# A change to a kernel

A Trainium2 kernel in raw Bass. Each change is traced through the code before it is run; then its result is given, and at the end why.

## The inputs

From the reference program:

~~~python
D_MODEL = 1024
BATCH = 1
SEQ = 512
DEPTH = 1
Q_BLOCK = 128
EPS = 1e-6
MLA_HEADS = 8
MLA_Q_LORA = 384
MLA_KV_LORA = 256
MLA_NOPE = 128
MLA_ROPE = 64
MLA_V = 128
ROPE_BASE = 10000.0
DSA_HEADS = 8
DSA_HEAD_DIM = 128
IDX_HEADS = 8
IDX_DIM = 64
DSA_TOPK_MAX = 256
NSA_HEADS = 8
NSA_GROUPS = 2
NSA_HEAD_DIM = 128
CMP_STRIDE = 16
CMP_LEN = 2 * CMP_STRIDE
CMP_HIDDEN = 256
SEL_BLOCK = 64
SEL_COUNT = 16
WINDOW = 512
REL_BUCKETS = 32
REL_MAX_DIST = 128
REL_HEADS = DSA_HEADS + NSA_HEADS
MEM_LEN = 256
CROSS_HEADS = 4
CROSS_HEAD_DIM = D_MODEL // CROSS_HEADS
D_FF = 4 * D_MODEL
N_BRANCH = 3
BRANCH_WIDTH = D_MODEL
NORM_PRE_MIX, NORM_POST_MIX, NORM_PRE_CROSS, NORM_MEM, NORM_POST_CROSS, NORM_PRE_MLP, NORM_POST_MLP = 0, 1, 2, 3, 4, 5, 6
N_NORMS = 7
D_IN = sum(IN_WIDTHS)
kernel_name = 'hybrid_mla_dsa_nsa_gated_block'
_drawn_inputs = setup_inputs
def setup_inputs(seed: int = 0) -> dict:
    key = jax.random.key(seed)
    ks = jax.random.split(key, 20)
    f32 = jnp.float32
    def nrm(k, shape):
        return jax.random.normal(k, shape, f32)
    def w(k, shape, fan_in):
        return nrm(k, shape) * fan_in ** -0.5
    dk = NSA_HEAD_DIM
    return {
        'x': nrm(ks[0], (BATCH, SEQ, D_MODEL)),
        'mem': nrm(ks[1], (BATCH, MEM_LEN, D_MODEL)),
        'positions': jnp.tile(jnp.arange(SEQ, dtype=jnp.int32)[None, :], (BATCH, 1)),
        'rel_bias': 0.5 * nrm(ks[2], (REL_BUCKETS, REL_HEADS)),
        'norm_gains': 1.0 + 0.05 * nrm(ks[3], (DEPTH, N_NORMS, D_MODEL)),
        'w_in': w(ks[4], (DEPTH, D_MODEL, D_IN), D_MODEL),
        'mla_q_norm': 1.0 + 0.05 * nrm(ks[5], (DEPTH, MLA_Q_LORA)),
        'mla_kv_norm': 1.0 + 0.05 * nrm(ks[6], (DEPTH, MLA_KV_LORA)),
        'mla_w_uq': w(ks[7], (DEPTH, MLA_Q_LORA, MLA_HEADS * (MLA_NOPE + MLA_ROPE)), MLA_Q_LORA),
        'mla_w_ukv': w(ks[8], (DEPTH, MLA_KV_LORA, MLA_HEADS * (MLA_NOPE + MLA_V)), MLA_KV_LORA),
        'nsa_cmp_pos': 0.5 * nrm(ks[9], (DEPTH, 2, CMP_LEN, dk)),
        'nsa_cmp_w1': w(ks[10], (DEPTH, 2, CMP_LEN * dk, CMP_HIDDEN), CMP_LEN * dk),
        'nsa_cmp_w2': w(ks[11], (DEPTH, 2, CMP_HIDDEN, dk), CMP_HIDDEN),
        'w_branch': w(ks[12], (DEPTH, N_BRANCH, BRANCH_WIDTH, D_MODEL), BRANCH_WIDTH),
        'w_out': w(ks[13], (DEPTH, D_MODEL, D_MODEL), D_MODEL),
        'cross_wq': w(ks[14], (DEPTH, D_MODEL, D_MODEL), D_MODEL),
        'cross_wkv': w(ks[15], (DEPTH, D_MODEL, 2 * D_MODEL), D_MODEL),
        'cross_wo': w(ks[16], (DEPTH, D_MODEL, D_MODEL), D_MODEL),
        'mlp_w1': w(ks[17], (DEPTH, D_MODEL, D_FF), D_MODEL),
        'mlp_w2': w(ks[18], (DEPTH, D_FF, D_MODEL), D_FF),
    }
def setup_inputs(seed=0):
    import zlib
    import numpy as np
    out = dict(_drawn_inputs(seed))
    spreads = {}
    factors = {'mla_q_norm': 3.792, 'mla_kv_norm': 2.708}
    for name, (base, spread) in spreads.items():
        noise = np.random.default_rng([zlib.crc32(name.encode()), seed]).standard_normal(out[name].shape)
        drawn = base * np.exp(spread * noise) if base else spread * noise
        out[name] = __import__('jax').numpy.asarray(drawn.astype(out[name].dtype))
    for name, factor in factors.items():
        out[name] = (out[name] * factor).astype(out[name].dtype)
    return out
~~~

## The kernel

This version passes the check below. Parts that the changes do not touch are left out, as marked.

~~~python
from contextlib import ExitStack
import numpy as np
import concourse.bass as bass
import concourse.mybir as mybir
F32 = mybir.dt.float32
F32R = mybir.dt.float32r
I32 = mybir.dt.int32
ALU = mybir.AluOpType
ACT = mybir.ActivationFunctionType
AX = mybir.AxisListType.X
P = 128
T = 512
NT = T // P
# ... lines 14 to 54 left out
def layer(nc, a, out):
    ctx = ExitStack()
    KB = 1024
    base = -(-nc.sbuf_base // 32) * 32
    def at(name, shape, kb, dt=F32):
        return nc.alloc_sbuf_tensor_at(name, shape, dt, offset=base + int(kb * KB))
    def sem(name):
        return ctx.enter_context(nc.semaphore(name))
    with ctx:
        raw = [at(f"raw{i}", [P, KD, SW], 8 * i) for i in range(2)]
        wh = [at(f"weight_high{i}", [P, KD, SW], 16 + 8 * i, F32R) for i in range(2)]
        wl = [at(f"weight_low{i}", [P, KD, SW], 32 + 8 * i, F32R) for i in range(2)]
        hTH = at("hidden_high", [P, KD, T], 48, F32R)
        hTL = at("hidden_low", [P, KD, T], 64, F32R)
        oTH = at("branch_out_high", [P, KD, T], 80, F32R)
        oTL = at("branch_out_low", [P, KD, T], 96, F32R)
        merged = at("merged", [P, KD, T], 112)
        qT = at("qT", [P, 2, T], 128)
        kT = at("kT", [P, 2, T], 132)
        vN = at("vN", [P, NT, 2 * P], 136)
        probs = at("probs", [P, 4, UNIT], 140)
        probsT = at("probsT", [P, 3, T], 160)
        xN = at("x_rows", [P, NT, D], 96)
        latN = at("latent_rows", [P, NT, 704], 80)
# ... lines 79 to 85 stand in the diff
        strip0 = at("causal_strip", [P, T], 150)
        posI = at("positions_int", [P, T], 154, I32)
        angle = at("angle", [P, T], 156)
        turns = at("turns", [P, T], 158)
        iqT = at("index_q", [P, 4, T], 112)
        ikT = at("index_k", [P, T], 120)
        gainRow = at("gain_row", [1, D], 124)
        ones = at("ones_row", [1, P], 204.5)
        iscore = at("index_score", [P, UNIT - P], 152)
        relu = at("index_relu", [P, 2, T], 200)
        selb = at("selection_bias", [P, UNIT - P], 200)
        strips = at("bias_strips", [P, 2, 2, T], 170)
        biased = at("selection_strips", [P, 2, UNIT], 178)
        kcT = at("kcT", [P, 2, T], 178)
        vcT = at("vcT", [P, 2, T], 182)
        flat_ = at("flat", [P, 2, 32, NC], 136)
        FLAT = 32 * 2 * NC
        flatS = [at(f"flat_stacked{kv}", [P, 2 * FLAT + P - 4 * NC], 144 + 16.25 * kv, F32R) for kv in range(2)]
        hidR = at("cmp_hidden_rows", [4 * NC, 2, SW], 194)
        fold = at("fold_rows", [4 * NC, 2 * NC], 198)
        hid = at("cmp_hidden", [P, 2, 2, 2 * NC], 188)
        cmpW2 = at("cmp_w2", [P, 2, 2, P], 189)
# ... lines 108 to 167 left out
        G = [ps("dense0", [P, 2, T]), ps("dense1", [P, 2, T])]
        SS = ps("score", [P, 2, T])
        S = [SS[:, 0, :], SS[:, 1, :]]
# ... lines 171 to 206 left out
        def merge_slabs(b, after=lambda name, n: None):
# ... lines 208 to 277 left out
        def half_pieces(s, dst, src):
            step = KD // pieces_of[s]
            return [(dst[:, k:k + step, :], src[:, k:k + step, :]) for k in range(0, KD, step)]
        def split_pieces(s, dst, src):
            if s == slab_at["lat", 2]:
                return [(dst[:, :, 0:P + 32], src[:, :, 0:P + 32])]
            if s == slab_at["krik",]:
                return [(dst[:, :, 0:P], src[:, :, 0:P])]
            if slab_at["uq", 0] <= s < slab_at["uq", 0] + 8 and (s - slab_at["uq", 0]) % 2 == 0:
                d = wide(dst, 3, 384)[:, :, 0:256].rearrange("p k (h c) -> p k h c", h=2)
                e = wide(dst, 3, 384)[:, :, 256:384].rearrange("p k (x h c) -> p k x h c", x=2, h=2)
                r = wide(src, 3, 384).rearrange("p k (h c) -> p k h c", c=192)
                return [(d, r[:, :, :, 0:128]), (e[:, :, 0], r[:, :, :, 128:160]), (e[:, :, 1], r[:, :, :, 160:192])]
            if slab_at["ukv", 0] <= s < slab_at["ukv", 0] + 8 and (s - slab_at["ukv", 0]) % 2 == 0:
                return [(wide(dst, 2, 512), wide(src, 2, 512))]
            return [(dst[:, :, :], src[:, :, :])]
        product_at, takers, ready_at, used_at = {}, [], {}, {}
# ... lines 295 to 319 left out
        for p in range(4):
            product(("m1", p), "A", slab_at["uq", p])
            product(("m2", p), "V", slab_at["uq", p])
# ... lines 323 to 333 left out
        def merge_products(b, after=lambda name, n: None):
# ... lines 335 to 395 left out
            return heldL[held[s]] if s in held else wl[s % 2]
        place_free = {s: used_at[s - 2] for s in range(2, SLABS)}
        place_free[slab_at["co", 0, 0]] = ready_at["cv", 1]
        place_free[slab_at["co", 0, 1]] = used_at[slab_at["cq", 2]]
        place_free[slab_at["co", 1, 1]] = ready_at["cq", 3]
        place_free[slab_at["up", 0, 1]] = used_at[slab_at["co", 1, 0]]
        def row_bank(name, n, t):
            g = product_at[(*name, 0, 0)]
            return G[(g + (n if name == ("co",) else t // 2)) % 2][:, t % 2, :]
        def row_rank(name, n, t):
            return 4 * (t // 2) + 2 * n + t % 2 if name == ("co",) else NT * n + t
        taken_count = [takers[:i + 1].count(t) for i, t in enumerate(takers)]
        UNITS_MLA, UNITS_DSA = 8, 16
        NSA_TILES = 4 * NT + 2
        TILE_NSA = UNITS_DSA * NT
        INDEX_TILES = 3 * 8
        INDEX = [S[0], S[1], PT, OT]
        INDEX_FIRST = 6
        s_setup = sem("setup_loaded")
        s_ident = sem("ident_loaded")
        s_gain = sem("gain_row_loaded")
# ... lines 417 to 422 stand in the diff
        s_strip0 = sem("causal_strip_loaded")
        loaded = [sem("slab_loaded0"), sem("slab_loaded1")]
        high_ready = sem("slab_high_ready")
        low_ready = sem("slab_low_ready")
        product_ready = sem("product_ready")
        taken = {"A": sem("product_taken_by_act"), "V": sem("product_taken_by_dve")}
        act_step = sem("act_step")
        dve_step = sem("dve_step")
        x_scaled = sem("x_rows_scaled")
        xsum_ready = sem("x_square_sums")
        xroot_ready = sem("x_root_arg")
        root_done = sem("root_done")
        hidden_high = sem("hidden_high_ready")
        hidden_split = sem("hidden_split")
        setup_taken = sem("setup_taken")
        bias_row_ready = sem("bias_row_ready")
        scratch_written = sem("scratch_written")
        angle_ready = sem("angle_ready")
        sine_ready = sem("sine_ready")
        latsum_ready = sem("latent_square_sums")
        lat_scaled = sem("latent_scaled")
# ... lines 444 to 553 left out
        def _(pe):
            def free(g):
                if g >= 2:
                    pe.wait_ge(taken[takers[g - 2]], taken_count[g - 2])
            def slab_half(s, half):
                pe.wait_ge(low_ready, split_at[s] - pieces_of[s] + 1 + half)
# ... lines 560 to 564 left out
            def t_mode(s, dst, cols, chunks, act, wait_chunk=None, k0=0, k_all=None, w0=0):
# ... lines 566 to 568 left out
                for k in range(chunks):
# ... lines 570 to 573 left out
                    for b, c in enumerate(cols):
                        mm = blocks3(dst[b], (c(high, w0 + k), c(low, w0 + k)), (act[0][:, k0 + k, :], act[1][:, k0 + k, :]),
                                     k0 + k == 0, k0 + k == k_all - 1)
                return mm
            def n_mode(s, dst, cols, chunks, act, tiles=NT, k0=0, wait_tile=None):
                high, low = wh[s % 2], wl[s % 2]
                slab_half(s, 0)
                for t in range(tiles):
                    if wait_tile:
                        wait_tile(t)
                    for k in range(chunks):
                        if t == 0 and k and k % (KD // pieces_of[s]) == 0:
                            slab_half(s, k * pieces_of[s] // KD)
                        mm = blocks3(dst(t), (act[0][:, k0 + k, t * P:(t + 1) * P], act[1][:, k0 + k, t * P:(t + 1) * P]),
# ... lines 588 to 654 left out
            pe.wait_ge(taken["A"], taken_count[product_at["iq", 0]])
            pe.wait_ge(taken["V"], taken_count[product_at["iq", 1]])
            pe.wait_ge(setup_taken, 1)
            index_next = [0]
            def index_pair():
                for half in range(2):
                    n = index_next[0]
                    i, h = 1 + n // 8, n % 8
                    rows = slice(64 * half, 64 * half + 64)
                    if n >= 4:
                        pe.wait_ge(index_taken, n - 3)
                    pe.matmul(INDEX[n % 4][:, 0:(i + 1) * P], iqT[rows, h // 2, i * P:(i + 1) * P],
                              ikT[rows, 0:(i + 1) * P], start=True, stop=True).then_inc(index_ready, 1)
# ... lines 668 to 674 left out
            def score_tile(n, terms, cols):
                if n >= 3:
                    pe.wait_ge(score_taken, n - 2)
                for j, (q, k) in enumerate(terms):
                    mm = pe.matmul(SCORE[n % 3][:, 0:cols], q, k, start=j == 0, stop=j == len(terms) - 1)
                mm.then_inc(score_ready, 1)
            def attention(heads, m):
# ... lines 682 to 696 left out
                turns, values = [], []
                for att, parts in heads:
                    for n, (unit, probs_of, i0, rows, value) in enumerate(parts):
                        turns.append((unit, probs_of, i0, rows, m))
                        values.append((att, n == 0, n == len(parts) - 1, value, i0, rows, m))
                        m += 1
                def begin(n):
                    turn_tile(*turns[n])
                def finish():
                    for n, value in enumerate(values):
                        value_tile(*value)
                        if n + 2 < len(turns):
                            turn_tile(*turns[n + 2])
# ... lines 710 to 728 left out
                free(g)
                v = G[g % 2][:, :, :].rearrange("p b (t h c) -> p (b t) h c", h=2, c=P)
                n_mode(s, lambda t: v[:, t, :, :],
                       lambda t, k: wide(t, 2, 512)[:, k, :].rearrange("p (h c) -> p h c", c=256)[:, :, P:2 * P],
                       2, (latH[:, 3:5, :], latL[:, 3:5, :]), wait_tile=None if p else index_chunk(0, 2)).then_inc(product_ready, 1)
            for p in range(4):
                s = slab_at["uq", p]
                g = product_at["m1", p]
                free(g)
                t_mode(s, two(g), [uq_cols(0), uq_cols(128)], 3, lat, None if p else index_chunk(1, 2)).then_inc(product_ready, 1)
                g = product_at["m2", p]
                free(g)
                t_mode(s, two(g)[0:1], [uq_cols(256)], 3, lat, None if p else index_chunk(0, 3)).then_inc(product_ready, 1)
                s = slab_at["ukv", p]
                g = product_at["m3", p]
                free(g)
                if p:
                    begin, finish = mla_values(p - 1)
                t_mode(s, two(g), [lambda t, k: wide(t, 2, 512)[:, k, 0:P], lambda t, k: wide(t, 2, 512)[:, k, 256:384]],
                       2, (latH[:, 3:5, :], latL[:, 3:5, :]), ahead(begin, 2) if p else index_chunk(0, 2)).then_inc(product_ready, 1)
                if p:
# ... lines 750 to 756 stand in the diff
                if p:
                    pe.wait_ge(attended_taken, 2 * p - 1)
# ... lines 759 to 766 stand in the diff
                begin, finish = last_values
                for n in range(GROUPS):
                    g = product_at["bg", b, n]
                    free(g)
                    t_mode(slab_at["bg", b, n], two(g), both, KD, hT, None if n else ahead(begin, KD)).then_inc(product_ready, 1)
                    if n == 0:
                        pe.wait_ge(taken["A"], taken_count[product_at[value_rows]])
                        finish()
                    after("bg", n)
                    g = product_at["bp", b, n]
                    free(g)
                    t_mode(slab_at["bp", b, n], two(g), both, KD, (oTH, oTL),
                           lambda k: pe.wait_ge(attended_taken, 8 * b + k + 1)).then_inc(product_ready, 1)
                    after("bp", n)
            merge(0, mla_values(3), ("m4", 3))
            def dsa_values(p):
                return attention([(8 + 2 * p + h, causal_parts(8 + 2 * p + h, h, lambda j, h=h: vN[:, j, h * P:(h + 1) * P]))
                        for h in range(2)], 32 + 8 * p)
            def dsa_v(p):
                g = product_at["dv", p]
                free(g)
                n_mode(slab_at["dv", p], tokens_out(g), all_cols, KD, hT).then_inc(product_ready, 1)
            for p in range(4):
# ... lines 790 to 800 left out
                pe.wait_ge(taken["A"], taken_count[product_at["dq", p]])
                pe.wait_ge(taken["V"], taken_count[product_at["dk", p]])
                if p:
                    pe.wait_ge(attended_taken, 8 + 2 * p - 1)
                for h in range(2):
                    for i in range(NT):
                        score_tile((8 + 2 * p + h) * NT + i, [(qT[:, h, i * P:(i + 1) * P], kT[:, h, 0:(i + 1) * P])], (i + 1) * P)
# ... lines 808 to 841 left out
            def compress():
# ... lines 843 to 845 left out
                pe.wait_ge(taken["A"], taken_count[product_at["hidT"]])
# ... lines 847 to 879 left out
            for p in range(4):
                r = p // 2
                if p:
# ... lines 883 to 886 left out
                    pe.wait_ge(taken["A"], taken_count[product_at["vv", (p - 1) // 2]])
# ... lines 888 to 890 left out
                pe.wait_ge(taken["A"], taken_count[product_at["nq", p]])
                pe.wait_ge(taken["V"], taken_count[product_at["kk", r]])
# ... lines 893 to 895 left out
                for h in range(2):
                    for w in range(2):
                        for i in range(NT):
                            score_tile(n, [(qT[:, h, i * P:(i + 1) * P], kT[:, w, 0:(i + 1) * P])], (i + 1) * P)
                            n += 1
                if p == 0:
                    pe.wait_ge(taken["V"], taken_count[product_at["cmp"]])
                for h in range(2):
                    pe.wait_ge(score_taken, n - 2)
                    for i in range(NT):
                        mm = pe.matmul(SCORE[n % 3][:, i * 32:i * 32 + NC], qT[:, h, i * P:(i + 1) * P],
# ... lines 907 to 919 left out
            def free_tile(name, n, t):
                g = product_at[(*name, n - 1, t)] if n else product_at[(*name, 0, 0)] - 2 + t // 2
                pe.wait_ge(taken[takers[g]], taken_count[g])
            def rows_tile(s, name, n, t, act, a0, first, last):
                high, low = wide(split_high(s), 4, T), wide(split_low(s), 4, T)
                c = slice(t * P, (t + 1) * P)
# ... lines 926 to 956 left out
            def free_rows(name, half):
                g = product_at[(*name, 1, 2 * half + 1)]
                pe.wait_ge(taken["V"], taken_count[g])
# ... lines 960 to 971 left out
            for n in range(2):
                g = product_at["cv", n]
                free(g)
                for kk in range(2):
# ... lines 976 to 978 left out
                    for t in range(2):
                        c = slice(t * P, (t + 1) * P)
# ... lines 981 to 1005 left out
            def cross_score(n, i):
                if i == 0:
                    pe.wait_ge(taken["A"], taken_count[product_at["cq", n]])
# ... lines 1009 to 1013 left out
                for b in range(2):
                    mm = pe.matmul(S[m % 2][:, 0:MEM], qT[:, b, i * P:(i + 1) * P], kxT[:, 2 * n + b, :], start=b == 0, stop=b == 1)
# ... lines 1016 to 1033 left out
            def co_tile(n, kk, t):
                if kk == 0 and t < 2:
                    g = product_at["co", 0, 0] - 2 + n
                    pe.wait_ge(taken["A"], taken_count[g])
                elif kk == 0:
                    pe.wait_ge(taken["V"], taken_count[product_at["co", n, t - 2]])
# ... lines 1040 to 1057 left out
            def up_half(n, half, at_chunk=None):
                c = slice(half * 2 * P, (half + 1) * 2 * P)
                act = (hTH[:, :, c], hTL[:, :, c])
                g = product_at["up", 0, n]
                dst = [G[g % 2][:, b, c] for b in range(2)]
                pe.wait_ge(taken["V"], taken_count[product_at["co", n, NT - 1]])
                return t_mode(slab_at["up", 0, n], dst, both, KD, act, at_chunk)
# ... lines 1065 to 1072 left out
            for f in range(2):
                for n in range(0 if f else 2, 8):
                    g = product_at["up", f, n]
                    if n < 2:
                        pe.wait_ge(taken["A"], taken_count[product_at["down", 0, 1, 2 * n + 1]])
# ... lines 1078 to 1097 left out
        def _(act):
# ... lines 1099 to 1101 left out
            def copy(dst, src, scale=1.0):
                return nc.scalar.activation(dst, src, ACT.Copy, scale=scale)
            def high(s):
# ... lines 1105 to 1109 left out
                if s in halved:
                    for dst, src in half_pieces(s, split_high(s), raw[s % 2]):
                        copy(dst, src).then_inc(high_ready, 1)
                    return
                for dst, src in split_pieces(s, split_high(s), raw[s % 2]):
                    ins = copy(dst, src)
# ... lines 1116 to 1157 left out
            nc.scalar.activation(sinT[:, :], sinT[:, :], ACT.Sin)
            nc.scalar.activation(cosT[:, :], cosT[:, :], ACT.Sin).then_inc(sine_ready, 1)
# ... lines 1160 to 1225 left out
            for p in range(4):
                s = slab_at["uq", p]
                ready(("m1", p))
                copy(qT[:, :, :], bank(("m1", p))[:, :, :]).then_inc(taken["A"], 1)
                if p == 0:
                    index_relu(INDEX_FIRST + 4, INDEX_FIRST + 10)
                ready(("m2", p))
# ... lines 1233 to 1239 left out
                copy(kT[:, :, :], bank(("m3", p))[:, :, :]).then_inc(taken["A"], 1)
# ... lines 1241 to 1253 left out
            def merge(b, tiles, first_tile):
                heads = [(8 * b + 6 + h, tiles) for h in range(2)]
                turned_begin(heads, first_tile)
                for n in range(GROUPS):
# ... lines 1258 to 1260 left out
                    if n or b:
                        last = product_at["bp", b, n - 1] if n else product_at["bp", b - 1, GROUPS - 1]
                        act.wait_ge(taken["V"], taken_count[last])
# ... lines 1264 to 1279 left out
            def compress_inputs():
                for kv, (name, dst) in enumerate((("kc", kcT), ("vc", vcT))):
                    ready(name)
                    copy(dst[:, :, :], bank(name)[:, :, :]).then_inc(taken["A"], 1)
# ... lines 1284 to 1296 left out
            for p in range(4):
                ready(("dq", p))
                if p == 0:
                    act.wait_ge(taken["V"], taken_count[product_at["bp", 0, GROUPS - 1]])
                copy(qT[:, :, :], bank(("dq", p))[:, :, :], HEAD_SCALE).then_inc(taken["A"], 1)
# ... lines 1302 to 1318 left out
            def nsa_query(p):
                ready(("nq", p))
                copy(qT[:, :, :], bank(("nq", p))[:, :, :], HEAD_SCALE).then_inc(taken["A"], 1)
# ... lines 1322 to 1324 left out
            for name, i in NSA_BEGIN:
                if name == "nq":
                    act.wait_ge(taken["V"], taken_count[product_at["bp", 1, GROUPS - 1]])
# ... lines 1328 to 1445 left out
            for n in range(GROUPS):
# ... lines 1447 to 1450 left out
                copy(qT[:, :, :], bank(("cq", n))[:, :, :], CROSS_SCALE).then_inc(taken["A"], 1)
# ... lines 1452 to 1485 left out
            for f in range(2):
# ... lines 1487 to 1498 left out
                for n in range(2):
                    for kk in range(3):
                        high(slab_at["down", f, n, kk] + 2)
                    for t in range(NT):
# ... lines 1503 to 1505 left out
                        else:
                            act.wait_ge(taken["V"], taken_count[product_at["down", 1, n, t]])
# ... lines 1508 to 1512 left out
        def _(dve):
            steps = [0]
            V = nc.vector
            def link(ins):
                steps[0] += 1
                ins.then_inc(dve_step, 1)
                dve.wait_ge(dve_step, steps[0])
# ... lines 1520 to 1523 left out
            def low(s):
                if s >= SLABS:
                    return
                if s in halved:
                    halves = zip(half_pieces(s, split_low(s), raw[s % 2]), half_pieces(s, split_high(s), raw[s % 2]))
                    for n, ((dst, src), (hi, _)) in enumerate(halves):
                        dve.wait_ge(high_ready, split_at[s] - pieces_of[s] + 1 + n)
                        V.tensor_tensor(dst, src, hi.bitcast(F32), ALU.subtract).then_inc(low_ready, 1)
# ... lines 1532 to 1534 left out
                for (dst, src), (hi, _) in pieces:
                    ins = V.tensor_tensor(dst, src, hi.bitcast(F32), ALU.subtract)
                ins.then_inc(low_ready, 1)
            def rest(dst, src, hi, gain):
                return V.scalar_tensor_tensor(dst, src, gain, hi.bitcast(F32), ALU.mult, ALU.subtract)
            def root_arg(dst, src, width):
                return V.tensor_scalar(dst, src, 1.0 / width, EPS, ALU.mult, ALU.add)
# ... lines 1542 to 1544 left out
            def x_scale(t):
                dve.wait_ge(root_done, t + 1)
                link(V.reciprocal(rstat[:, t:t + 1], nstat[:, t:t + 1]))
                if t == 0:
                    dve.wait_ge(gain_spread, 1)
                V.scalar_tensor_tensor(xN[:, t, :], xN[:, t, :], rstat[:, t:t + 1], G[1][:, :, :].rearrange("p b c -> p (b c)"),
                                       ALU.mult, ALU.mult).then_inc(x_scaled, 1)
            def x_low(t):
                c = slice(t * P, (t + 1) * P)
                dve.wait_ge(hidden_high, t + 1)
                V.tensor_tensor(hTL[:, :, c], XB[t][:, :, :].rearrange("p b (k c) -> p (b k) c", c=P),
                                hTH[:, :, c].bitcast(F32), ALU.subtract).then_inc(hidden_split, 1)
# ... lines 1557 to 1560 left out
            def first_low(half):
                c = slice(half * KD // 2, (half + 1) * KD // 2)
                dve.wait_ge(high_ready, half + 1)
                V.tensor_tensor(wl[0][:, c, :], raw[0][:, c, :], wh[0][:, c, :].bitcast(F32), ALU.subtract).then_inc(low_ready, 1)
# ... lines 1565 to 1570 left out
            x_low(1)
            x_norm(3)
            x_low(2)
            x_low(3)
            low(1)
            low(slab_at["lat", 0] + 2)
            ready("setup")
            V.tensor_copy(gains, SS[:, 0, 0:61])
            V.tensor_copy(posT, SS[:, 0, 64:128])
            V.tensor_copy(biasRow[:, P:], SS[0:16, 1, :]).then_inc(setup_taken, 1)
            dve.wait_ge(s_pos, 32)
            link(V.tensor_copy(angle[:, :], posI[:, :]))
            link(V.tensor_scalar(angle[:, :], angle[:, :], turn[:, 0:1], None, ALU.mult))
            MAGIC = 1.5 * 2.0 ** 23
            C1 = 6.28125
            C2 = 2 * np.pi - C1
            PI = 3.1415925
            for dst, quarter in ((sinT, 0.0), (cosT, 0.25)):
                link(V.tensor_scalar(turns[:, :], angle[:, :], 1 / (2 * np.pi), quarter, ALU.mult, ALU.add))
                link(V.tensor_scalar(turns[:, :], turns[:, :], MAGIC, None, ALU.add))
                link(V.tensor_scalar(turns[:, :], turns[:, :], -MAGIC, -quarter, ALU.add, ALU.add))
                link(V.scalar_tensor_tensor(dst[:, :], turns[:, :], -C1, angle[:, :], ALU.mult, ALU.add))
# ... lines 1593 to 1619 stand in the diff
            root_arg(nstat[:, 0:4], stat[:, 0:4], DQ)
            root_arg(nstat[:, 4:8], stat[:, 4:8], DKV).then_inc(latsum_ready, 1)
            dve.wait_ge(sine_ready, 1)
            link(V.tensor_scalar(sinT[:, :], sinT[:, :], turn[:, 1:2], None, ALU.mult))
            rotate_key()
            low(slab_at["krik",] + 2)
            dve.wait_ge(root_done, 5)
            link(V.reciprocal(rstat[:, 0:8], nstat[:, 0:8]))
            for t in range(NT):
                V.tensor_scalar(latN[:, t, 0:DQ], latN[:, t, 0:DQ], rstat[:, t:t + 1], None, ALU.mult)
# ... lines 1630 to 1635 stand in the diff
            for i in range(3):
                dve.wait_ge(lat_high, i + 1)
                for b in range(2 if i < 2 else 1):
                    c = 2 * i + b
                    ins = rest(latL[:, c, :], bank(("latT", i))[:, b, :], latH[:, c, :], gains[:, 56 + c:57 + c])
                ins.then_inc(taken["V"], 1)
            dve.wait_ge(s_strip0, 16)
            dve.wait_ge(taken["A"], taken_count[product_at["lat", 2]])
            def iscore_of(i):
                return iscore[:, TRI[i] - P:TRI[i] - P + (i + 1) * P]
            def index_add(first, last):
                for n in range(first, last):
                    i, h = 1 + n // 8, n % 8
                    dve.wait_ge(index_taken, n + 1)
                    r = relu[:, n % 2, 0:(i + 1) * P]
                    if h == 0:
                        ins = V.tensor_scalar(iscore_of(i), r, iw[:, i, h:h + 1], None, ALU.mult)
                    else:
                        dve.wait_ge(index_added, n)
                        ins = V.scalar_tensor_tensor(iscore_of(i), r, iw[:, i, h:h + 1], iscore_of(i), ALU.mult, ALU.add)
                    ins.then_inc(index_added, 1)
                    if h == 7:
                        dve.wait_ge(index_added, n + 1)
                        d = iscore[:, TRI[i] - P + i * P:TRI[i] - P + (i + 1) * P]
                        link(V.tensor_tensor(d, d, strip0[:, T - P:], ALU.add))
            index_add(0, INDEX_FIRST + 10)
            rounds = [(i, k) for i in range(1, NT) for k in range(TOPK // 8)]
            def select(first, count):
                for i, k in rounds[first:first + count]:
                    w = iscore_of(i)
                    link(V.max(top8, w))
                    link(V.match_replace(w, top8, w, FILL))
                    if k == TOPK // 8 - 1:
                        ins = V.tensor_scalar(selb[:, TRI[i] - P:TRI[i] - P + (i + 1) * P], w, FILL, NEG,
                                              ALU.not_equal, ALU.mult)
                        ins.then_inc(selection_ready, 1)
            def softmax_in(n, slot, bias_of, scale=1.0):
                for i in range(NT):
                    cols = (i + 1) * P
                    dve.wait_ge(score_ready, n + i + 1)
                    V.tensor_tensor_reduce(out=probs[:, slot, TRI[i]:TRI[i] + cols], in0=SCORE[(n + i) % 3][:, 0:cols],
                                           in1=bias_of(i, cols), scale=scale, scalar=-3.0e38, op0=ALU.add, op1=ALU.max,
                                           accum_out=rowmax[:, 4 * slot + i:4 * slot + i + 1]).then_inc(score_taken, 1)
                dve.wait_ge(score_taken, n + NT)
                V.tensor_scalar(negmax[:, 4 * slot:4 * slot + 4], rowmax[:, 4 * slot:4 * slot + 4], -1.0, None,
                                ALU.mult).then_inc(negmax_ready, 1)
            def normalise(u, slot, gate=None):
                dve.wait_ge(exp_done, u + 1)
                r = rtotal[:, 4 * slot:4 * slot + 4]
                ins = V.reciprocal(r, total[:, 4 * slot:4 * slot + 4])
                if gate is not None:
                    link(ins)
                    ins = V.tensor_tensor(r, r, gate, ALU.mult)
                link(ins)
                for i in range(NT):
                    t = probs[:, slot, TRI[i]:TRI[i] + (i + 1) * P]
                    ins = V.tensor_scalar(t, t, rtotal[:, 4 * slot + i:4 * slot + i + 1], None, ALU.mult)
                ins.then_inc(probs_ready, 1)
            def head_low(att):
                dve.wait_ge(attended_high, att + 1)
# ... lines 1696 to 1702 stand in the diff
                if p:
                    for h in range(2):
                        head_low(2 * (p - 1) + h)
                for h in range(2):
                    softmax_in((2 * p + h) * NT, h, lambda i, cols: strip0[:, T - cols:], MLA_SCALE)
                low(s + 3)
                for h in range(2):
                    normalise(2 * p + h, h)
                select(4 * p, 4)
            def merge(b):
                for n in range(GROUPS):
                    if n == 0:
                        for h in range(2):
                            head_low(8 * b + 6 + h)
                    low(slab_at["bg", b, n] + 2)
                    if b == 0:
                        select(16 + 8 * n, 4)
                    if b == 1 and n:
                        low(slab_at["cw", *compress_step("bg", n)] + 2)
                        low(slab_at["bp", b, n] + 2)
                    if b == 2 and n:
                        merged_low(n - 1)
                    ready(("bp", b, n))
                    dve.wait_ge(taken["A"], taken_count[product_at["bg", b, n]])
                    if b:
# ... lines 1728 to 1730 left out
                        ins = V.tensor_tensor(gated[:, :, :], bank(("bp", b, n))[:, :, :], sig[:, :, :], ALU.mult)
                    else:
                        ins = V.tensor_tensor(merged[:, 2 * n:2 * n + 2, :], bank(("bp", b, n))[:, :, :], sig[:, :, :], ALU.mult)
# ... lines 1734 to 1742 left out
            def merged_low(n):
                dve.wait_ge(merged_high, n + 1)
                c = slice(2 * n, 2 * n + 2)
                V.tensor_tensor(mgL[:, c, :], merged[:, c, :], mgH[:, c, :].bitcast(F32), ALU.subtract).then_inc(merged_ready, 1)
            def compress_inputs():
# ... lines 1748 to 1750 left out
                V.tensor_tensor(fold[:, :], ident[0:4 * NC, 0:2 * NC], ident[0:4 * NC, 2 * NC:4 * NC], ALU.add)
                for kv, src in enumerate((kcT, vcT)):
                    name = ("kc", "vc")[kv]
                    dve.wait_ge(taken["A"], taken_count[product_at[name]])
                    if kv:
                        dve.wait_ge(flat_split, 1)
                    for r in range(2):
                        row = src[:, r, :]
                        window = bass.AP(row.tensor, row.offset, [row.ap[0], (1, 32), (16, NC)])
                        ins = V.tensor_tensor(flat_[:, r, :, :], window, posT[:, kv * 32:(kv + 1) * 32].unsqueeze(2).broadcast_to((P, 32, NC)), ALU.add)
# ... lines 1761 to 1764 left out
                    for r in range(2):
                        ins = V.tensor_tensor(v[:, :, (2 + r) * NC:(3 + r) * NC], flat_[:, r, :, :],
                                              v[:, :, r * NC:(r + 1) * NC].bitcast(F32), ALU.subtract)
                    ins.then_inc(flat_split, 1)
            merge(0)
            for p in range(4):
                low(slab_at["dq", p] + 2)
                ready(("dk", p))
                V.tensor_copy(kT[:, :, :], bank(("dk", p))[:, :, :]).then_inc(taken["V"], 1)
# ... lines 1774 to 1791 left out
            def nsa_key(r):
                ready(("kk", r))
                dve.wait_ge(merge_added, GROUPS)
                V.tensor_copy(kT[:, :, :], bank(("kk", r))[:, :, :]).then_inc(taken["V"], 1)
# ... lines 1796 to 1802 left out
            for p in range(4):
# ... lines 1804 to 1822 left out
                for h in range(2):
# ... lines 1824 to 1826 left out
                    V.tensor_tensor(t, SCORE[n % 3][:, 0:P].rearrange("p (t c) -> p t c", c=32)[:, :, 0:NC], late[:, :, :], ALU.add).then_inc(score_taken, 1)
                    n += 1
                    dve.wait_ge(score_taken, n)
                    link(V.tensor_reduce(m, t, AX, ALU.max))
                    link(V.tensor_scalar(m, m, -1e20, None, ALU.max))
                    V.tensor_tensor(t, t, m.unsqueeze(2).broadcast_to((P, NT, NC)), ALU.subtract).then_inc(cmpmax_ready, 1)
# ... lines 1833 to 1838 left out
                for h in range(2):
                    dve.wait_ge(cmpexp_done, 2 * p + h + 1)
                    m, s_, q = (x[:, 4 * h:4 * h + 4] for x in (maxC, totC, rC))
                    link(V.tensor_reduce(s_, probC[:, h, :, 0:NC], AX, ALU.add))
                    link(V.tensor_scalar(m, s_, 0.0, None, ALU.is_equal))
                    link(V.tensor_tensor(s_, s_, m, ALU.add))
                    link(V.reciprocal(q, s_))
                    link(V.tensor_tensor(q, q, gateN[:, :, 2 * p + h], ALU.mult))
                    t = probC[:, h, :, 0:NC]
                    V.tensor_tensor(t, t, q.unsqueeze(2).broadcast_to((P, NT, NC)), ALU.mult).then_inc(probs_ready, 1)
# ... lines 1849 to 1853 left out
            link(V.reciprocal(rstat[:, 0:2], nstat[:, 0:2]))
            for t in range(2):
                V.tensor_scalar(memN[:, t, :], memN[:, t, :], rstat[:, t:t + 1], None, ALU.mult).then_inc(mem_scaled, 1)
# ... lines 1857 to 1860 left out
            def row_evict(j, name, n, t):
                dve.wait_ge(row_squared[j], row_rank(name, n, t) + 1)
                c = slice(n * T, (n + 1) * T)
                V.tensor_tensor(yN[:, t, c], row_bank(name, n, t), gainPost[j][:, c], ALU.mult).then_inc(taken["V"], 1)
            def row_sum(j, t):
                dve.wait_ge(row_squared[j], row_rank((("wo",), ("co",), ("down", 1))[j], 1, t) + 1)
                q = rowSquares[j]
                V.tensor_tensor(rowRoot[j][:, t:t + 1], q[:, t:t + 1], q[:, 4 + t:5 + t], ALU.add).then_inc(row_summed[j], 1)
            def row_residual(j, t):
                dve.wait_ge(row_rooted[j], t + 1)
                link(V.reciprocal(rowRstd[j][:, t:t + 1], rowRoot[j][:, t:t + 1]))
                V.scalar_tensor_tensor(XN[:, t, :], yN[:, t, :], rowRstd[j][:, t:t + 1], XN[:, t, :],
                                       ALU.mult, ALU.add).then_inc(resid_ready[j], 1)
            def hidden_row(j, t):
                dve.wait_ge(pre_rooted[j], t + 1)
                link(V.reciprocal(preRstd[j][:, t:t + 1], preRoot[j][:, t:t + 1]))
                V.scalar_tensor_tensor(yN[:, t, :], XN[:, t, :], preRstd[j][:, t:t + 1], gainPre[j][:, :],
                                       ALU.mult, ALU.mult).then_inc(hrow_ready[j], 1)
            def hidden_tile_low(j, t):
                c = slice(t * P, (t + 1) * P)
                dve.wait_ge(hhigh[j], t + 1)
                V.tensor_tensor(hTL[:, :, c], (W, SS)[t % 2][:, :, :].rearrange("p b (k c) -> p (b k) c", c=P),
                                hTH[:, :, c].bitcast(F32), ALU.subtract).then_inc(hlow[j], 1)
# ... lines 1884 to 1920 left out
            def cross_low(n):
                for b in range(2):
                    c = 2 * n + b
                    dve.wait_ge(catt_high, c + 1)
                    V.tensor_tensor(coL[:, c, :], (OT, S[1])[b][:, :], coH[:, c, :].bitcast(F32), ALU.subtract).then_inc(catt_taken, 1)
            def cross_probs(n):
# ... lines 1927 to 1931 left out
                link(V.reciprocal(rtotal[:, 0:4], total[:, 0:4]))
                for i in range(NT):
                    ins = V.tensor_scalar(probX[:, i, :], probX[:, i, :], rtotal[:, i:i + 1], None, ALU.mult)
# ... lines 1935 to 1971 left out
            def up_low(n):
                dve.wait_ge(up_high, n + 1)
                c = slice(2 * (n % 8), 2 * (n % 8) + 2)
                V.tensor_tensor(h1L[:, c, :], h1[:, n % 2, :, :], h1H[:, c, :].bitcast(F32), ALU.subtract).then_inc(up_ready, 1)
            for f in range(2):
# ... lines 1977 to 1981 left out
                for n in range(2):
                    for kk in range(3):
                        low(slab_at["down", f, n, kk] + 2)
                    if f:
                        for t in range(NT):
                            ready(("down", 1, n, t))
                            y = yN[:, t, n * T:(n + 1) * T]
                            dve.wait_ge(taken["A"], taken_count[product_at["down", 0, n, t]])
                            V.tensor_tensor(y, row_bank(("down", 1), n, t), y, ALU.add).then_inc(taken["V"], 1)
                            if n:
                                dve.wait_ge(taken["V"], taken_count[product_at["down", 1, n, t]])
                                V.tensor_tensor(scaled[:, t, :], y, gainPost[2][:, T:], ALU.mult).then_inc(last_scaled, 1)
                                row_sum(2, t)
                                dve.wait_ge(row_rooted[2], t + 1)
                                V.reciprocal(rowRstd[2][:, t:t + 1], rowRoot[2][:, t:t + 1]).then_inc(row_inverse, 1)
                                dve.wait_ge(row_inverse, t + 1)
                                dve.wait_ge(last_scaled, t + 1)
                                V.scalar_tensor_tensor(XN[:, t, T:], scaled[:, t, :], rowRstd[2][:, t:t + 1], XN[:, t, T:],
                                                       ALU.mult, ALU.add).then_inc(out_ready, 1)
                                dve.wait_ge(first_scaled, t + 1)
                                V.scalar_tensor_tensor(XN[:, t, 0:T], yN[:, t, 0:T], rowRstd[2][:, t:t + 1], XN[:, t, 0:T],
                                                       ALU.mult, ALU.add).then_inc(out_ready, 1)
                    low(slab_at["down", f, n, 3] + 2)
                    if f and n == 0:
                        for t in range(NT):
                            dve.wait_ge(row_squared[2], t + 1)
                            y = yN[:, t, 0:T]
                            V.tensor_tensor(y, y, gainPost[2][:, 0:T], ALU.mult).then_inc(first_scaled, 1)
# ... lines 2010 to 2023 stand in the diff
            load_strips(1)
            pool.wait_ge(selection_ready, NT - 1)
            for p in range(4):
                if p:
                    pool.wait_ge(score_taken, (UNITS_MLA + 2 * p) * NT)
                    if p < 3:
                        load_strips(p + 1)
                pool.wait_ge(strips_loaded[p % 2], 16 * (p // 2 + 1))
                for h in range(2):
                    for i in range(1, NT):
                        cols = (i + 1) * P
                        ins = Q.tensor_tensor(biased[:, h, TRI[i]:TRI[i] + cols], strip_of(p, h, cols),
                                              selb[:, TRI[i] - P:TRI[i] - P + cols], ALU.add)
                    ins.then_inc(biased_ready, 1)
            def merge(b):
                for n in range(GROUPS):
                    if b == 2 and n == GROUPS - 1:
                        pool.wait_ge(product_ready, ready_at["bg", 2, n])
                        pool.dma_start(memN[:, :, :], out_row(a["mem"])).then_inc(mem_loaded, 16)
                    pool.wait_ge(taken["V"], taken_count[product_at["bp", b, n]])
                    m = merged[:, 2 * n:2 * n + 2, :]
                    Q.tensor_tensor(m, m, gated[:, :, :], ALU.add).then_inc(merge_added, 1)
# ... lines 2046 to 2055 left out
            def load_gain(dst, norm, signal):
                pool.dma_start(dst[:, :], a["norm_gains"][0, norm].partition_broadcast(P)).then_inc(signal, 16)
# ... lines 2058 to 2064 left out
            for n in range(16):
                pool.wait_ge(taken["A"], taken_count[product_at["up", n // 8, n % 8]])
                t = h1[:, n % 2, :, :]
                Q.tensor_tensor(t, t, t, ALU.mult).then_inc(up_squared, 1)
# ... lines 2069 to 2083 left out
~~~

## The check

Each version is built for the chip and then run in the instruction-level simulator with its race detector on. The run must end, and the outputs must be finite and agree with the reference within bounds. A version can fail by a data race, a semaphore race, a deadlock, NaN or inf, wrong values, a read of memory that it has not written, or a refusal by the build. The simulator fills memory that was never written with NaN and refuses most reads of bytes that still belong to an earlier tile.

## Change 1, to the kernel above

~~~diff
--- before.py
+++ after.py
@@ -79,7 +79,9 @@
         latH = at("latent_high", [P, 5, T], 170, F32R)
         latL = at("latent_low", [P, 5, T], 180, F32R)
         qrT = at("q_rope", [P, T], 190)
-        krT = [at("k_rope_even", [P, T], 192), at("k_rope_odd", [P, T], 124)]
+        qrS = [at("q_rope_stacked0", [P, T], 122, F32R), at("q_rope_stacked1", [P, T], 126, F32R)]
+        krH = at("k_rope_high_twice", [P, T], 192, F32R)
+        krL = [at("k_rope_low_even", [P, T], 124, F32R), at("k_rope_low_odd", [P, T], 158, F32R)]
         cosT = at("cosT", [P, T], 194)
         sinT = at("sinT", [P, T], 196)
         ropeTmp = at("rope_tmp", [P, T], 198)
@@ -417,6 +419,10 @@
         eps_ready = sem("eps_ready")
         gain_spread = sem("gain_row_spread")
         rope_zeroed = sem("rope_keys_zeroed")
+        rope_turned = sem("rope_turned")
+        rope_high = sem("rope_high_ready")
+        rope_split = sem("rope_split")
+        rope_key = sem("rope_key_high_ready")
         s_x = [sem(f"x_loaded{t}") for t in range(NT)]
         s_first = sem("first_half_slab_loaded")
         s_pos = sem("positions_loaded")
@@ -750,7 +756,7 @@
                     finish()
                 else:
                     mla_v(p)
-                pe.wait_ge(taken["V"], taken_count[product_at["m2", p]])
+                pe.wait_ge(rope_split, p + 1)
                 pe.wait_ge(taken["A"], taken_count[product_at["m3", p]])
                 if p == 0:
                     pe.wait_ge(index_taken, INDEX_TILES)
@@ -759,8 +765,9 @@
                 for h in range(2):
                     for i in range(NT):
                         q = slice(i * P, (i + 1) * P)
-                        score_tile((2 * p + h) * NT + i, [(qT[:, h, q], kT[:, h, 0:(i + 1) * P]),
-                                                          (qrT[:, q], krT[h][:, 0:(i + 1) * P])], (i + 1) * P)
+                        c = slice(0, (i + 1) * P)
+                        score_tile((2 * p + h) * NT + i, [(qT[:, h, q], kT[:, h, c]), (qrS[h][:, q], krH[:, c]),
+                                                          (qrS[h][:, q], krL[h][:, c])], (i + 1) * P)
                 if p:
                     mla_v(p)
             def merge(b, last_values, value_rows, after=lambda name, n: None):
@@ -1593,27 +1600,38 @@
                 link(V.scalar_tensor_tensor(dst[:, :], turns[:, :], -C2, dst[:, :], ALU.mult, ALU.add))
                 ins = V.tensor_scalar(dst[:, :], dst[:, :], PI, -PI, ALU.min, ALU.max)
             ins.then_inc(angle_ready, 1)
-            def rotate(name, dst):
+            def rotate(p, dst):
+                name = ("m2", p)
                 ready(name)
                 b = bank(name)
+                if p:
+                    dve.wait_ge(rope_split, p)
                 V.tensor_tensor(dst[:, :], b[:, 0, :], cosT[:, :], ALU.mult)
                 V.tensor_tensor(ropeTmp[0:64, :], b[64:128, 0, :], sinT[64:128, :], ALU.mult)
-                link(V.tensor_tensor(ropeTmp[64:128, :], b[0:64, 0, :], sinT[0:64, :], ALU.mult))
-                V.tensor_tensor(dst[:, :], dst[:, :], ropeTmp[:, :], ALU.add).then_inc(taken["V"], 1)
+                V.tensor_tensor(ropeTmp[64:128, :], b[0:64, 0, :], sinT[0:64, :], ALU.mult).then_inc(taken["V"], 1)
+                dve.wait_ge(taken["V"], taken_count[product_at[name]])
+                V.tensor_tensor(dst[:, :], dst[:, :], ropeTmp[:, :], ALU.add).then_inc(rope_turned, 1)
             def rotate_key():
                 ready("krik")
                 b = bank("krik")
-                V.tensor_tensor(turns[0:64, :], b[0:64, 0, :], cosT[0:64, :], ALU.mult)
+                V.tensor_tensor(angle[0:64, :], b[0:64, 0, :], cosT[0:64, :], ALU.mult)
                 V.scalar_tensor_tensor(ropeTmp[0:32, :], b[32:64, 0, :], -1.0, sinT[32:64, :], ALU.mult, ALU.mult)
                 link(V.tensor_tensor(ropeTmp[32:64, :], b[0:32, 0, :], sinT[0:32, :], ALU.mult))
-                link(V.tensor_tensor(turns[0:64, :], turns[0:64, :], ropeTmp[0:64, :], ALU.add))
-                dve.wait_ge(rope_zeroed, 2)
+                link(V.tensor_tensor(angle[0:64, :], angle[0:64, :], ropeTmp[0:64, :], ALU.add))
+                V.tensor_copy(ikT[0:64, :], b[64:128, 0, :])
+                V.tensor_copy(ikT[64:128, :], b[64:128, 0, :]).then_inc(taken["V"], 1)
+            def split_key():
+                dve.wait_ge(rope_zeroed, 1)
+                V.memset(krL[1][:, :].bitcast(F32), 0.0)
+                for x in range(2):
+                    half = angle[32 * x:32 * x + 32, :]
+                    for h in range(2):
+                        ins = V.tensor_copy(krH[64 * x + 32 * h:64 * x + 32 * h + 32, :], half)
+                link(ins)
                 for h in range(2):
                     for x in range(2):
-                        r = 64 * x + 32 * h
-                        V.tensor_copy(krT[h][r:r + 32, :], turns[32 * x:32 * x + 32, :])
-                V.tensor_copy(ikT[0:64, :], b[64:128, 0, :])
-                V.tensor_copy(ikT[64:128, :], b[64:128, 0, :]).then_inc(taken["V"], 1)
+                        k = slice(64 * x + 32 * h, 64 * x + 32 * h + 32)
+                        V.tensor_tensor(krL[h][k, :], angle[32 * x:32 * x + 32, :], krH[k, :].bitcast(F32), ALU.subtract)
             low(slab_at["lat", 1] + 2)
             low(slab_at["lat", 2] + 2)
             dve.wait_ge(latsum_ready, NT)
@@ -1630,6 +1648,7 @@
                 V.tensor_scalar(latN[:, t, DQ:DQ + DKV], latN[:, t, DQ:DQ + DKV], rstat[:, 4 + t:5 + t], None,
                                 ALU.mult).then_inc(lat_scaled, 1)
             low(slab_at["iq", 0] + 2)
+            split_key()
             ready(("iq", 1))
             V.tensor_copy(iqT[:, 2:4, :], bank(("iq", 1))[:, :, :]).then_inc(taken["V"], 1)
             low(slab_at["iq", 1] + 2)
@@ -1696,7 +1715,7 @@
                 V.tensor_tensor(oTL[:, att % 8, :], ATT[att % 2][:, :], oTH[:, att % 8, :].bitcast(F32), ALU.subtract).then_inc(attended_taken, 1)
             for p in range(4):
                 s = slab_at["uq", p]
-                rotate(("m2", p), qrT)
+                rotate(p, qrT)
                 low(s + 2)
                 if p == 0:
                     index_add(INDEX_FIRST + 10, INDEX_TILES)
@@ -2010,14 +2029,24 @@
         @block.gpsimd
         def _(pool):
             Q = nc.gpsimd
-            Q.memset(krT[0][:, :], 0.0).then_inc(rope_zeroed, 1)
             pool.wait_ge(x_scaled, NT)
-            Q.memset(krT[1][:, :], 0.0).then_inc(rope_zeroed, 1)
+            Q.memset(krL[0][:, :].bitcast(F32), 0.0).then_inc(rope_zeroed, 1)
             pool.wait_ge(setup_taken, 1)
             pool.dma_start(scratch, biasRow[:, :]).then_inc(scratch_written, 16)
             def load_strips(k):
                 src = bass.AP(scratch.tensor, 2 * k * (T + P) + 1, [(1, P), (T + P, 2), (1, T)])
                 pool.dma_start(strips[:, k % 2, :, :], src).then_inc(strips_loaded[k % 2], 16)
+            for p in range(4):
+                pool.wait_ge(rope_turned, p + 1)
+                for h in range(2):
+                    Q.tensor_copy(qrS[h][:, :], qrT[:, :]).then_inc(rope_high, 1)
+                pool.wait_ge(rope_high, 2 * p + 2)
+                for h in range(2):
+                    for x in range(2):
+                        hi, lo = 64 * x + 32 * h, 64 * x + 32 - 32 * h
+                        ins = Q.tensor_tensor(qrS[h][lo:lo + 32, :], qrT[hi:hi + 32, :], qrS[h][hi:hi + 32, :].bitcast(F32),
+                                              ALU.subtract)
+                ins.then_inc(rope_split, 1)
             pool.wait_ge(scratch_written, 16)
             pool.wait_ge(product_ready, ready_at["m4", 3])
             load_strips(0)
~~~

### Trace

1. Hunks in order.
   - Layout: `krT` goes. `qrS` lands at 122 and 126 KB, `krH` at 192, `krL` at 124 and 158. Each is `[P, T]` F32R, 2 KiB per partition.
   - Four semaphores are added: `rope_turned`, `rope_high`, `rope_split`, `rope_key`.
   - PE waits `rope_split >= p + 1` instead of the take of `m2`.
   - Score tiles take three terms instead of two.
   - `rotate` takes `p`, releases its bank earlier and signals `rope_turned`. `rotate_key` uses `angle` instead of `turns`. `split_key` is new.
   - `split_key()` is called after `low(slab_at["iq", 0] + 2)`.
   - The call becomes `rotate(p, qrT)`.
   - Pool zeroes `krL[0]` only, then runs a four-trip split loop.

2. Does the new layout collide with live data? `gainRow` is 124 to 128. Pool waits `x_scaled` 4 before it zeroes `krL[0]`, and `x_scale` first waits `gain_spread`, so the gain row's reader is done. `ikT` ends at 122 and `qrS[0]` is 122 to 124. `merged` covers 112 to 128, but its first DVE write waits for `("bp", 0, n)`, which PE issues after all MLA scores. No overlap is live there.

3. Is `krL[1]` at 158 free when DVE zeroes it? It overlays `turns`, whose last reader is the `-C2` line, and that line is linked. It also overlays `probs` slot 3 (155 to 160), while MLA passes `h`, slots 0 and 1. `rotate_key` no longer touches `turns`. The place is free.

4. `angle` is 156 to 158, and `iscore` is 1152 columns from 152, so it ends at 156.5. Could index scores destroy the key? `split_key()` stands before `index_add(0, INDEX_FIRST + 10)` on DVE. The overlapping columns 1024 to 1151 belong to i = 3, which is far later. The last trig read of `angle` was by a linked instruction. This closes.

5. The rope algebra needs a check. The `uq` split puts head h, half x, at rows 64x + 32h. For h = 0 Pool copies all of `qrT`, then writes low parts: x = 0 hi 0, lo 32; x = 1 hi 64, lo 96. For h = 1 it writes hi 32, lo 0 and hi 96, lo 64. `krH` gets rows 0, 32, 64 and 96, so all 128 are written, with both head positions holding the same key half. Thus `qrS[h]` times `krH` gives (high + low) times key high. `krL[h]` is nonzero only on head h's rows and adds high times key low. The sum is as intended.

6. Pool order: the copies increment `rope_high` by two per trip, and the wait is `2 * p + 2`, giving 2, 4, 6, 8. The subtractions therefore follow both full copies. Each subtraction has both inputs at `hi`, and only the output starts at `lo`. `rope_split` is raised by the last of four Pool instructions. They write 32-row pieces, and the Trainium skill warns that consecutive Pool instructions are no barrier between Q7 cores. Here the rows handled by the last one belong to particular cores, and the increment is on that instruction only. Each core runs its queue in order and the completion needs all eight cores, idle ones included, so earlier shares are done by then. This closes.

7. Reuse over p: `rotate` waits `rope_split >= p` for p = 1, 2, 3 before it rewrites `qrT`, so Pool's reads of trip p - 1 are over. Pool rewrites `qrS` after `rope_turned` p + 1. DVE raises that after both `softmax_in` calls of p - 1, which wait for all eight `score_ready` counts. PE is therefore done with the old `qrS`.

8. Could the new waits form a cycle? For p = 0, DVE `rotate(0)` needs `m2` from PE; PE then issues m3 and `mla_v` and waits `rope_split` 1; Pool needs `rope_turned` 1. DVE signals it without waiting for scores. For p = 3 the chain is alike, except that DVE's `rotate` also waits `rope_split` 3, and PE runs `finish()` before its wait and `mla_v` only after the scores. Pool's next work formerly waited for `("m4", 3)`, which lies after the MLA scores in any case. `split_key` waits `rope_zeroed` 1, which Pool raises after `x_scaled` 4, and DVE issued those earlier. No cycle shows.

9. `rotate` now increments `taken["V"]` on the third instruction, the last that reads the bank, and waits for its own count before adding. One take remains per product. `rotate_key` still ends with one take of `krik`. The counts hold. `rope_key` is never waited on and is harmless.

10. Who writes `krH` and `krL` before PE reads them? DVE does, in `split_key`. `link(ins)` on the last copy orders the `krH` copies and the `krL[1]` memset before the subtractions. `rope_turned` comes later on the same FIFO DVE, so `rope_split` 1 implies them.

11. Are the operands of those subtractions legal? The line is `V.tensor_tensor(krL[h][k, :], angle[32 * x:32 * x + 32, :], krH[k, :].bitcast(F32), ALU.subtract)`. Both inputs are SBUF tensors. Start partitions by (h, x):
   - (0, 0): `angle` 0, `krH` 0, equal.
   - (0, 1): `angle` 32, `krH` 64, different.
   - (1, 0): `angle` 0, `krH` 32, different.
   - (1, 1): `angle` 32, `krH` 96, different.

   Three of four start in different quadrants. The Trainium skill's VectorE page states that the compiler back end compares the start partitions of the SBUF inputs of `tensor_tensor` and refuses the instruction with NCC_IBIR297 when they differ. It also gives a hang condition for such pairs.

12. Is another printed line exempt in the same way? `rotate` and `rotate_key` pair a PSUM bank with one SBUF table, so there is one SBUF input. The added `dst + ropeTmp` starts both at 0, and `angle + ropeTmp` also starts both at 0. Only the `split_key` line mixes quadrants. The `krH` copies have a single input, so a shifted output is outside that rule.

13. Weighing: ordering, space and arithmetic close. The `krL` subtraction in `split_key` breaks an operand rule that needs no schedule and is met before the simulator starts. The residual doubt is whether this build applies the back end's comparison. The forecast is that the build refuses the kernel at the three mismatched `tensor_tensor` instructions.

Verdict before the run: the build refuses it (chance of passing: 27 in 100).

### Result

The version passed the check.

## Why change 1 passed

A near version failed with a data race:

~~~text
RaceCondition: Serialization hazard (Pool instruction with Q7 core 2 writing SBUF partitions 32-47 then Pool instruction with Q7 core 0 writing SBUF partitions 32-47): the earlier instruction is Pool instruction #8 and engine Pool is only synchronized with Pool instructions through #7 when the current instruction issues; two Q7 cores both reading, or both writing, the same 16 SBUF partitions at the same time can corrupt data and hang the Pool engine (seen on trn2 hardware). Make the Pool engine wait for the earlier instruction's completion before it issues the current one.
Earlier instruction:
[cut]
~~~

From that version to this one:

~~~diff
--- before.py
+++ after.py
@@ -2041,6 +2041,6 @@
                 for h in range(2):
                     Q.tensor_copy(qrS[h][:, :], qrT[:, :]).then_inc(rope_high, 1)
+                pool.wait_ge(rope_high, 2 * p + 2)
                 for h in range(2):
-                    pool.wait_ge(rope_high, 2 * p + h + 1)
                     for x in range(2):
                         hi, lo = 64 * x + 32 * h, 64 * x + 32 - 32 * h
~~~

The riskiest place is Pool's split loop, where a full-height operation meets 32-row ones. `Q.tensor_copy(qrS[h][:, :], qrT[:, :])` starts at partition 0, so core 2 writes partitions 32-47. The subtraction for h = 0, x = 0 has `lo` = 32. Cores are counted from the operand's start, so core 0 writes those same partitions. The two may touch different tensors; sharing the 16 partitions is enough.

`pool.wait_ge(rope_high, 2 * p + 2)`, placed before the `h` loop, makes both copies finish before any subtraction issues.

The near version waited `2 * p + h + 1`. At h = 0 that covers only the first copy, so the copy to `qrS[1]` could still be running. The message fits: core 2 then core 0 write 32-47, and Pool is synchronised through #7 while #8 is the earlier instruction. The text that would name #8 is cut, but only an operation that starts at partition 0 puts core 2 on 32-47, and at h = 0 the second copy is the only such Pool instruction that the wait leaves open.

The four subtractions all run on cores 0 and 1 and visit each 16-row group with the same core, and none writes rows of a tensor that another of them reads or writes, so they need no wait between them. The next trip's copies follow `rope_turned`, which DVE raises only after `rope_split`. The deciding rule is the message's.

The trace in hindsight. Step 13 went wrong. Step 11 counts the start partitions and reports the page correctly, but step 13 took the page's NCC_IBIR297 refusal of the `krL` subtraction in `split_key` as a rule of this build. This check accepted the three instructions, so it does not enforce that refusal; whether neuron-cc would refuse them is not shown here. The passing version still has those operands.

Step 11 also mentioned the hang condition without applying it. By the page's model each mismatched subtraction is followed by a held instruction: (1, 0) and (1, 1) change the first input's quadrant, and the `iqT` copy moves the SBUF output from quadrant 3 to 0. So the trn2 condition is not met; not run on a chip.

Step 6 noticed the copies finish first, but said only that rows "belong to particular cores". It never counted cores from start 0 against start 32, which shows why the wait must cover both copies.

Step 10 credits DVE alone; Pool zeroes `krL[0]`, ordered by `dve.wait_ge(rope_zeroed, 1)`.

To carry over. When Pool follows full-height operations with ones starting at another partition, count cores from each start and check that the wait covers every earlier operation in which a different core also reads, or also writes, the same 16 partitions, even on another tensor. For mixed-quadrant VectorE inputs, apply the page's held and hang conditions, and keep the compiler's refusal apart from what this check enforces.
